# A change to a kernel

A Trainium2 kernel in Tile. Each change is traced through the code before it is run; then its result is given, and at the end why.

## The inputs

From the reference program:

~~~python
D_MODEL = 1024
BATCH = 1
SEQ = 256
DEPTH = 2
N_HEADS = 16
HEAD_DIM = D_MODEL // N_HEADS
N_KV_GROUPS = 4
HEADS_PER_GROUP = N_HEADS // N_KV_GROUPS
N_BRANCH = 3
CMP_LEN = 32
CMP_STRIDE = 16
CMP_HIDDEN = 4 * HEAD_DIM
SLC_LEN = 64
SLC_TOP_N = 16
WINDOW = 512
Q_BLOCK = 64
D_FF = 2816
CONV_WIDTH = 3
RMS_EPS = 1e-6
NEG_INF = -1e30
FORCE_SCORE = 1e30
kernel_name = "yoco_shortconv_nsa_macaron_trunk"
_drawn_inputs = setup_inputs
def setup_inputs(seed: int = 0) -> dict:
    key = jax.random.key(seed)
    ks = jax.random.split(key, 20)
    f32 = jnp.float32
    D = D_MODEL
    n_a = DEPTH // 2
    n_b = DEPTH - n_a
    kv_cols = N_BRANCH * 2 * N_KV_GROUPS * HEAD_DIM
    def dense(k, shape, fan_in):
        return jax.random.normal(k, shape, f32) * fan_in ** -0.5
    def small(k, shape, s):
        return jax.random.normal(k, shape, f32) * s
    return {
        "x": jax.random.normal(ks[0], (BATCH, SEQ, D), f32),
        "c": jax.random.normal(ks[1], (BATCH, D), f32),
        "ada_w": dense(ks[2], (DEPTH, D, 9 * D), D),
        "ada_b": small(ks[3], (DEPTH, 9 * D), 0.01),
        "norm_g": 1.0 + small(ks[4], (DEPTH, 3, 2, D), 0.05),
        "ffn_w_in": dense(ks[5], (DEPTH, 2, D, 2 * D_FF), D),
        "ffn_w_out": dense(ks[6], (DEPTH, 2, D_FF, D), D_FF),
        "a_w_in": dense(ks[7], (n_a, D, 3 * D), D),
        "a_conv": dense(ks[8], (n_a, CONV_WIDTH, D), CONV_WIDTH),
        "a_w_out": dense(ks[9], (n_a, D, D), D),
        "kv_norm_g": 1.0 + small(ks[10], (D,), 0.05),
        "kv_ada_w": dense(ks[11], (D, 2 * D), D),
        "kv_ada_b": small(ks[12], (2 * D,), 0.01),
        "kv_w": dense(ks[13], (D, kv_cols), D),
        "cmp_pos": small(ks[14], (2, CMP_LEN, HEAD_DIM), 0.1),
        "cmp_w1": dense(ks[15], (2, CMP_LEN * HEAD_DIM, CMP_HIDDEN), CMP_LEN * HEAD_DIM),
        "cmp_w2": dense(ks[16], (2, CMP_HIDDEN, HEAD_DIM), CMP_HIDDEN),
        "b_w_in": dense(ks[17], (n_b, D, N_HEADS * HEAD_DIM + N_BRANCH * N_HEADS), D),
        "b_w_out": dense(ks[18], (n_b, N_HEADS * HEAD_DIM, D), N_HEADS * HEAD_DIM),
    }
def setup_inputs(seed=0):
    import zlib
    import numpy as np
    out = dict(_drawn_inputs(seed))
    spreads = {}
    factors = {'ada_b': 2.838, 'kv_norm_g': 3.079, 'kv_ada_b': 8.0, 'cmp_pos': 9.158}
    for name, (base, spread) in spreads.items():
        noise = np.random.default_rng([zlib.crc32(name.encode()), seed]).standard_normal(out[name].shape)
        drawn = base * np.exp(spread * noise) if base else spread * noise
        out[name] = jnp.asarray(drawn.astype(out[name].dtype))
    for name, factor in factors.items():
        out[name] = (out[name] * factor).astype(out[name].dtype)
    return out
~~~

## The kernel

This version passes the check below. Parts that the changes do not touch are left out, as marked.

~~~python
from contextlib import ExitStack
import numpy as np
import concourse.bass as bass
import concourse.tile as tile
from concourse import mybir
from concourse._compat import with_exitstack
F32 = mybir.dt.float32
F32R = mybir.dt.float32r
AF = mybir.ActivationFunctionType
OP = mybir.AluOpType
AX = mybir.AxisListType
D = 1024
S = 256
KC = 8
FC = 22
NH = 16
EPS = 1e-6
ADA = [(1, 0, 2), (4, 3, 5), (7, 6, 8), (19, 18, None), (10, 9, 11), (13, 12, 14), (16, 15, 17)]
class Trunk:
    RAW = 3
    UNITS = 6
    GEM = 3
    G_FFN = (1.5, 1.5, 1.5, 0.45)
    G_CONV = 0.75
    G_KV = 1.25
    G_ATT = 1.5
    def __init__(self, ctx, tc, aps):
        self.tc, self.nc, self.a = tc, tc.nc, aps
        self.const = ctx.enter_context(tc.tile_pool(name="const", bufs=1))
        self.wp = ctx.enter_context(tc.tile_pool(name="wp", bufs=1))
        self.tmp = ctx.enter_context(tc.tile_pool(name="tmp", bufs=2))
        self.ps = ctx.enter_context(tc.tile_pool(name="ps", bufs=1, space=bass.MemoryType.PSUM))
        self.gp = ctx.enter_context(tc.tile_pool(name="gp", bufs=1))
        self.big = ctx.enter_context(ExitStack())
        ctx.enter_context(tc.manual_schedule())
    def quarter(self):
        return self.wp.tile([128, 1024], F32, name="quarter", bufs=5)
    def swap(self, name):
        self.big.close()
        self.pool = self.big.enter_context(self.tc.tile_pool(name=name, bufs=1))
        return self.pool
    def w_init(self):
        a = self.a
        p = self.plan = []
        def half(name, src, h, pool="A"):
            p.append((src, [(*name, 2 * h + i) for i in range(2)], pool, 1024))
        def wi(n, b, h, pool="A"):
            half(("wi", n, b), a["wi"][n, b, h], h, pool)
        def wo(n, b):
            p.append((a["wo"][n, b], [("wo", n, b, i) for i in range(2)], "B", 1024))
        def ffn(n, late, pools="AAAB"):
            if not late:
                for i in range(4):
                    wi(n, i // 2, i % 2, pools[i])
                wo(n, 0)
                wi(n, 2, 0)
                wi(n, 2, 1)
            for b in range(2, 10):
                wi(n, b + 1, 0)
                if late and b == 2:
                    wo(n, 0)
                wo(n, b - 1)
                wi(n, b + 1, 1)
            wo(n, 9)
            wo(n, 10)
        def cv(j, h, pool="A"):
            half(("cv", j), a["cv"][j, h], h, pool)
        wi(0, 2, 0), wi(0, 2, 1)
        ffn(0, True)
        for j in range(6):
            cv(j, 0)
# ... lines 72 to 75 left out
        half(("ao",), a["ao"][3], 3)
        ffn(1, False, "ABAA")
        for h in range(2):
            half(("vv",), a["vv"][h], h)
        for h in range(2):
            half(("kk",), a["kk"][h], h, "AB"[h])
        for i in range(2):
            half(("kw", i), a["kw"][i], 0, "B")
        ffn(2, False, "AABA")
        for h in range(2):
            half(("q0",), a["q0"][h], h)
        p.append((a["bg"], [("bg", 0)], "A", 384))
        p.extend((a["w1"][i], [], None, 2048) for i in range(4))
        for i in range(2):
            half(("q1", i), a["q1"][i], 0)
        for i in range(4):
            half(("bo",), a["bo"][i], i, "AAAB"[i])
        ffn(3, False, "BAAA")
        self.units = [(i, u) for i, q in enumerate(p) for u in range(len(q[1]))]
        self.whole = [i for i, q in enumerate(p) if not q[1]]
        self.raw, self.spl = {}, {}
        self.n_dma = self.n_spl = 0
    def w_dma(self, upto):
        while self.n_dma < min(upto, len(self.plan)):
            src, keys, _, n = self.plan[self.n_dma]
            t = self.wp.tile([128, 2048], F32, name="raw", bufs=self.RAW)
            w = n * max(len(keys), 1)
            self.nc.sync.dma_start(t[:, :w], src)
            self.raw[self.n_dma] = t
            self.n_dma += 1
    def fwd(self, n, g=0.0):
        nc = self.nc
        todo = []
        for i, u in self.units[self.n_spl:self.n_spl + n]:
            keys, pool, w = self.plan[i][1:]
            self.w_dma(i + 1)
            raw = self.raw[i][:, u * w:u * w + w]
            pl, bufs, tag = (self.wp, self.UNITS, "A") if pool == "A" else (self.pool, 4, "B")
            hi = pl.tile([128, 1024], F32R, name="whi" + tag, bufs=bufs)
            lo = pl.tile([128, 1024], F32R, name="wlo" + tag, bufs=bufs)
            nc.scalar.activation(hi[:, :w], raw, AF.Copy)
            self.spl[keys[u]] = (hi, lo)
            todo.append((i, u == len(keys) - 1, hi[:, :w], lo[:, :w], raw))
            self.n_spl += 1
        for i, last, hi, lo, raw in todo:
            self.pump(g / len(todo))
            nc.vector.tensor_sub(lo, raw, hi.bitcast(F32))
            if last:
                self.raw.pop(i)
                self.w_dma(i + 1 + self.RAW)
        if not todo:
            self.pump(g)
    def w_whole(self):
        i = self.whole.pop(0)
        self.w_dma(i + 1)
        def free():
            self.raw.pop(i)
            self.w_dma(i + 1 + self.RAW)
        return self.raw[i], free
    def unit(self, *key):
        while key not in self.spl:
            self.fwd(1)
        return self.spl[key]
    def g_init(self):
        o = []
        for sc, sh, gt in ADA:
            o += [(m, k) for k in range(KC) for m in (sc, sh)]
            if gt is not None:
                o += [(gt, k) for k in range(KC)]
        self.g_order = o
        self.g_raw = {}
        self.n_gd = self.n_g = 0
        self.credit = 0.0
        self.g_count = dict.fromkeys(range(20), 0)
        self.g_done = set()
    def g_dma(self, upto):
        while self.n_gd < min(upto, len(self.g_order)):
            i = self.n_gd % 11
            if self.n_gd < 16 and i < 8:
                t = self.pool.tile([128, D], F32R, name="whiB" if i < 4 else "wloB", bufs=4).bitcast(F32)
            else:
                t = self.gp.tile([128, D], F32, name="graw", bufs=self.GEM)
            self.nc.sync.dma_start(t, self.a["ada"][self.n_gd])
            self.g_raw[self.n_gd] = t
            self.n_gd += 1
# ... lines 161 to 166 left out
        self.nc.vector.scalar_tensor_tensor(w, w, 1.0, self.sc, op0=OP.mult, op1=OP.mult,
                                            accum_out=self.mod[:, m, k:k + 1])
# ... lines 169 to 190 left out
    def g_need(self, m):
        while m not in self.g_done:
            self.g_step()
    def pump(self, rate):
        self.credit += rate
        while self.credit >= 1:
            self.g_step()
            self.credit -= 1
    def bank(self, name="in"):
        return self.ps.tile([128, 512], F32, name=name, bufs=2)
    def mm3(self, out, xh, xl, wh, wl, start, stop):
        mm = self.nc.tensor.matmul
        mm(out, xh, wh, start=start, stop=False, skip_group_check=True)
        mm(out, xh, wl, start=False, stop=False, skip_group_check=True)
        mm(out, xl, wh, start=False, stop=stop, skip_group_check=True)
    def prod(self, name, t, o=None, us=range(4)):
        o = o or self.bank()
        ts = slice(t * 128, t * 128 + 128)
        for u in us:
            wh, wl = self.unit(*name, u)
            for k in (2 * u, 2 * u + 1):
                sl = slice(k % 2 * 512, k % 2 * 512 + 512)
                self.mm3(o, self.hx[:, k, 0, ts], self.hx[:, k, 1, ts], wh[:, sl], wl[:, sl], k == 0, k == KC - 1)
            if t:
                self.spl.pop((*name, u))
        return o
    def prod_out(self, t, rows, first, last, each=None):
        ts = slice(t * 128, t * 128 + 128)
        if first:
            self.y[t] = [self.ps.tile([128, 512], F32, name="y", bufs=4) for _ in range(2)]
        un = [self.unit(*key) for _, key in rows]
        for c in range(2):
            sl = slice(c * 512, c * 512 + 512)
            for i, (h, _) in enumerate(rows):
                self.mm3(self.y[t][c], h[:, 0, ts], h[:, 1, ts], un[i][0][:, sl], un[i][1][:, sl],
                         first and i == 0, last and i == len(rows) - 1)
            if each:
                each(c)
        if t:
            for _, key in rows:
                self.spl.pop(key)
    def turned(self, src, n):
        o = self.bank("tr")
        for i in range(n):
            self.nc.tensor.transpose(o[:, i * 128:i * 128 + 128], src[:, i * 128:i * 128 + 128], self.ident)
        return o[:, :n * 128].rearrange("p (n t) -> p n t", n=n)
    def hilo(self, h, src):
        self.nc.scalar.activation(h[0], src, AF.Copy)
        self.nc.vector.tensor_sub(h[1], src, h[0].bitcast(F32))
    def row_of(self, m):
        self.g_need(m)
        for c in range(2):
            o = self.bank("tr")
            for i in range(4):
                self.nc.tensor.transpose(o[:, i * 128:i * 128 + 128],
                                         self.mod[:, m, 4 * c + i:4 * c + i + 1].to_broadcast([128, 128]), self.ident)
            self.nc.scalar.activation(self.G[:, c * 512:c * 512 + 512], o, AF.Copy)
    def squares(self, src, name, c):
        nc = self.nc
        if c == 0:
            self.st = {**getattr(self, "st", {}), name: self.tmp.tile([128, 4], F32, name="st" + name)}
        s = self.st[name]
        nc.scalar.activation(self.tmp.tile([128, 512], F32, name="junk", bufs=1), src, AF.Square, scale=1.0 / 32,
                             accum_out=s[:, c:c + 1])
        add = lambda o, x, y, op=OP.add: nc.gpsimd.tensor_tensor(o, x, y, op=op)
        if c == 0:
            add(s[:, 2:3], s[:, 0:1], self.eps)
# ... lines 258 to 261 left out
    def mean_y(self, t, c):
        self.r[t] = self.squares(self.y[t][c], "y%d" % t, c)
    def gated(self, t, c):
        sl = slice(c * 512, c * 512 + 512)
        self.nc.vector.tensor_mul(self.Z[:, t, sl], self.y[t][c], self.G[:, sl])
    def post_x(self, t, c):
        sl = slice(c * 512, c * 512 + 512)
        x = self.X[:, t, sl]
        self.nc.vector.scalar_tensor_tensor(x, self.Z[:, t, sl], self.r[t], x, op0=OP.mult, op1=OP.add)
    def mean_x(self, t, c):
        self.r2[t] = self.squares(self.X[:, t, c * 512:c * 512 + 512], "x%d" % t, c)
    def normed(self, t, c):
        sl = slice(c * 512, c * 512 + 512)
        self.nc.vector.tensor_scalar(self.Z[:, t, sl], self.X[:, t, sl], self.r2[t], None, op0=OP.mult)
    def h_turned(self, t):
        return [self.turned(self.Z[:, t, c * 512:c * 512 + 512], 4) for c in range(2)]
    def h_split(self, t, p, ma, mb, between={}):
        nc = self.nc
        ts = slice(t * 128, t * 128 + 128)
        a, b = self.mod[:, ma, :], self.mod[:, mb, :]
        hi, lo = self.hx[:, :, 0, ts], self.hx[:, :, 1, ts]
        h = [self.tmp.tile([128, 4, 128], F32, name="h32") for _ in range(2)]
        for k in range(4):
            nc.scalar.activation(h[0][:, k, :], p[0][:, k, :], AF.Identity, bias=b[:, k:k + 1], scale=a[:, k:k + 1])
            nc.scalar.activation(hi[:, k, :], h[0][:, k, :], AF.Copy)
            if k == 0:
                nc.vector.tensor_mul(h[1], p[1], a[:, 4:8, None].to_broadcast([128, 4, 128]))
            nc.vector.tensor_sub(lo[:, k, :], h[0][:, k, :], hi[:, k, :].bitcast(F32))
            if k == 0:
                nc.vector.tensor_add(h[1], h[1], b[:, 4:8, None].to_broadcast([128, 4, 128]))
            if k in between:
                between[k]()
        nc.scalar.activation(hi[:, 4:8, :], h[1], AF.Copy)
        nc.vector.tensor_sub(lo[:, 4:8, :], h[1], hi[:, 4:8, :].bitcast(F32))
    def turn_over(self, rows, ma, mb, first, mid=None, more=(1, 2)):
        self.g_need(ma)
        self.g_need(mb)
        def each0(c):
            if c == 0 and mid:
                mid()
            self.mean_y(0, c)
            self.gated(0, c)
        def each1(c):
            if c == 0:
                for i in range(2):
                    self.post_x(0, i)
                    self.mean_x(0, i)
                self.gated(1, 0)
                self.mean_y(1, 0)
        self.prod_out(0, rows, False, True, each0)
        self.prod_out(1, rows, False, True, each1)
        self.normed(0, 0)
        self.normed(0, 1)
        self.mean_y(1, 1)
        self.gated(1, 1)
        P = lambda f, *a: lambda: f(*a)
        self.h_split(0, self.h_turned(0), ma, mb, {1: P(self.post_x, 1, 0), 2: P(self.post_x, 1, 1)})
        for i in range(2):
            self.mean_x(1, i)
        first[0]()
        self.fwd(more[0])
        self.normed(1, 0)
        self.normed(1, 1)
        self.fwd(more[1])
        first[1]()
        p = self.h_turned(1)
        first[2]()
        self.h_split(1, p, ma, mb)
        first[3]()
    def ffn_pool(self):
        self.swap("fp")
    def H_tile(self):
        return self.pool.tile([128, 2, 2, S], F32R, name="H", bufs=4)
    def evac_in(self, o):
        nc = self.nc
        sg = self.tmp.tile([128, 256], F32, name="sg")
        ht = self.tmp.tile([128, 256], F32, name="ht", bufs=4)
        nc.scalar.activation(sg, o[:, 0:256], AF.Silu)
        nc.vector.tensor_mul(ht, o[:, 256:512], sg)
        return ht
    def turn_in(self, ht, H, t):
        ts = slice(t * 128, t * 128 + 128)
        o = self.turned(ht, 2)
        return lambda: self.hilo((H[:, :, 0, ts], H[:, :, 1, ts]), o)
    def rows(self, n, b):
        return [(self.Hs[b][:, i], ("wo", n, b, i)) for i in range(2)]
    def pair(self, name, evac):
        o = {}
        def p0():
            o[0] = self.prod((*name, 0), 0)
        def p1():
            evac(0, 0, o.pop(0))
            o[1] = self.prod((*name, 1), 0, None, range(1))
        def p2():
            self.prod((*name, 1), 0, o[1], range(1, 4))
        def p3():
            evac(1, 0, o.pop(1))
        return p0, p1, p2, p3
    def ffn_first(self, n):
        self.ht = {}
        return self.pair(("wi", n), lambda b, t, o: self.ht.__setitem__((b, t), self.evac_in(o)))
    def ffn_head(self, n):
        ht = self.ht
        H = self.Hs = {b: self.H_tile() for b in range(2)}
        o = self.prod(("wi", n, 0), 1)
        self.fwd(2)
        for b in range(2):
            self.turn_in(ht[b, 0], H[b], 0)()
        ht[0, 1] = self.evac_in(o)
        o = self.prod(("wi", n, 1), 1)
        self.fwd(2)
        self.turn_in(ht[0, 1], H[0], 1)()
        ht[1, 1] = self.evac_in(o)
        self.y = [None, None]
        self.prod_out(0, self.rows(n, 0), True, False)
        self.fwd(2)
        self.turn_in(ht[1, 1], H[1], 1)()
        self.prod_out(1, self.rows(n, 0), True, False)
    def ffn(self, n, mg, nxt, first=None):
        g = self.G_FFN[n]
        Hs = self.Hs
        wait = [1]
        if first is not None:
            wait = [0, 1]
            self.y = [None, None]
        new = first is not None
        for b in range(2, 11):
            last = b == 10
            o = self.prod(("wi", n, b), 0) if first is None else first
            first = None
            self.fwd(3 if last else 2, g)
            h0 = self.evac_in(o)
            o = self.prod(("wi", n, b), 1)
            self.fwd(3 if last else 2 * len(wait), g)
            h1 = self.evac_in(o)
            H = Hs[b] = self.H_tile()
            self.turn_in(h0, H, 0)()
            if last:
                self.fwd(3)
                return nxt(self.rows(n, 9) + self.rows(n, 10), lambda: self.turn_in(h1, H, 1)())
            for i, q in enumerate(wait):
                self.prod_out(0, self.rows(n, q), new and i == 0, False)
            e = self.turn_in(h1, H, 1)
            self.fwd(1, g / 2)
            e()
            self.fwd(1, g / 2)
            for i, q in enumerate(wait):
                self.prod_out(1, self.rows(n, q), new and i == 0, False)
                Hs.pop(q)
            new = False
            wait = [b]
            if b == 7:
                self.row_of(mg)
    def conv_first(self):
        nc = self.nc
        y1 = self.Z.rearrange("p t c -> p (t c)").rearrange("p (k t) -> p k t", k=KC)
        V = {}
        Hs = self.Hs = {}
        zero = self.tmp.tile([128, 16], F32, name="zero", bufs=1)[:, 0:2]
        nc.vector.memset(zero, 0.0)
        then = self.then = {}
        def evac(j, t, o):
            ts = slice(t * 128, t * 128 + 128)
            q, p = divmod(j, 3)
            if p < 2:
                cs = self.tmp.tile([128, 256], F32, name="sg")
                vt = self.tmp.tile([128, 256], F32, name="ht", bufs=4)
                nc.scalar.activation(cs, o[:, 0:256], AF.Copy)
                nc.vector.tensor_mul(vt, o[:, 256:512], cs)
                def f():
                    tr = self.turned(vt, 2)
                    if t == 0:
                        V[j] = self.quarter()[:, :2 * (2 + S)].rearrange("p (i t) -> p i t", i=2)
                        nc.vector.tensor_copy(V[j][:, :, 0:2], zero[:, None, :].to_broadcast([128, 2, 2]))
                    v = V[j]
                    nc.scalar.activation(v[:, :, 2 + t * 128:130 + t * 128], tr, AF.Copy)
                    if t:
                        for i in range(2):
# ... lines 440 to 446 left out
            else:
                bm = self.quarter()
                bs, m = bm[:, :512], bm[:, 512:].rearrange("p (i t) -> p i t", i=4)
                nc.scalar.activation(bs, o, AF.Copy)
                def f():
                    tr = self.turned(bs, 4)
                    nc.vector.tensor_mul(m, tr, y1[:, 4 * q:4 * q + 4, ts])
                    for i in range(2):
                        if t == 0:
                            Hs[2 * q + i] = self.H_tile()
                        H = Hs[2 * q + i]
                        self.hilo((H[:, :, 0, ts], H[:, :, 1, ts]), m[:, 2 * i:2 * i + 2, :])
# ... lines 459 to 461 left out
    def conv(self, nxt):
        g = self.G_CONV
        Hs, evac, then = self.Hs, self.evac, self.then
        self.y = [None, None]
        o = self.prod(("cv", 0), 1)
        self.fwd(2, g)
        then[0, 0]()
        then[1, 0]()
        evac(0, 1, o)
        o = self.prod(("cv", 1), 1)
        self.fwd(2, g)
        then[0, 1]()
        evac(1, 1, o)
        for j in range(2, 6):
            o = self.prod(("cv", j), 0)
            self.fwd(3 if j in (2, 3) else 2, g)
            then[j - 1, 1]()
            evac(j, 0, o)
            o = self.prod(("cv", j), 1)
            self.fwd(3 if j in (2, 3) else 2, g)
            then[j, 0]()
            evac(j, 1, o)
            if j == 4:
                self.row_of(5)
        rows = lambda a, b: [(Hs[k // 2][:, k % 2], ("ao", k)) for k in range(a, b)]
        self.prod_out(0, rows(0, 4), True, False)
        self.fwd(2, g)
        then[5, 1]()
        self.prod_out(1, rows(0, 4), True, False)
        self.fwd(2)
        return nxt(rows(4, 8), None)
    def proj(self, name):
        o = self.bank().rearrange("p (c t) -> p c t", c=2)
        mm = self.nc.tensor.matmul
        for u in range(2):
            wh, wl = self.unit(*name, u)
            for k in range(4 * u, 4 * u + 4):
                for c in range(2):
                    sl = slice((k % 4 * 2 + c) * 128, (k % 4 * 2 + c) * 128 + 128)
                    hh, hl = self.hx[:, k, 0, :], self.hx[:, k, 1, :]
                    self.mm3(o[:, c, :], wh[:, sl], wl[:, sl], hh, hl, k == 0 and c == 0, k == KC - 1)
            self.spl.pop((*name, u))
        return o
    def kv_evac(self, b, t, o):
        nc = self.nc
        if b == 0:
            nc.scalar.activation(self.VN[:, t], o.rearrange("p (b k) -> p b k", b=2), AF.Copy)
            return
        ks = self.tmp.tile([128, 4, 128], F32, name="h32")
        nc.scalar.activation(ks.rearrange("p n t -> p (n t)"), o, AF.Copy)
        def f():
            tr = self.turned(ks.rearrange("p n t -> p (n t)"), 4)
            nc.scalar.activation(self.KT[:, :, :, t * 128:t * 128 + 128], tr.rearrange("p (b a) t -> p b a t", b=2),
                                 AF.Copy)
        self.then[t] = f
    def kv_first(self):
        v = lambda t, **k: t.rearrange("p (a b c) -> p a b c", **k)
        self.KT = v(self.quarter(), a=2, b=2)
        self.VN = v(self.quarter(), a=2, b=2)
        self.BD = self.quarter().rearrange("p (a b) -> p a b", a=8)
        self.KC = self.const.tile([128, 2, 32], F32, name="KC")
        self.then = {}
        o = {}
        def p0():
            o[0] = self.prod(("vv",), 0)
        def p1():
            self.kv_evac(0, 0, o[0])
            o[1] = self.prod(("kk",), 0, None, range(1))
        def p2():
            self.prod(("kk",), 0, o[1], range(1, 4))
        def p3():
            self.kv_evac(1, 0, o[1])
        return p0, p1, p2, p3
    def kv_block(self, e):
        nc = self.nc
        b = self.proj(("kw", e))
        self.fwd(2)
        T2 = self.H_tile().rearrange("p a b t -> p (a b) t").bitcast(F32)
        kc = self.BD[:, 4 * e:4 * e + 4].rearrange("p (a b) n -> p a (b n)", a=2)
# ... lines 541 to 546 left out
        return T2
    def kv_side(self, first):
        g = self.G_KV
        T2 = [self.kv_block(0)]
        self.then[0]()
        self.pump(g)
        o = self.prod(("vv",), 1)
        self.fwd(2)
        self.kv_evac(0, 1, o)
        self.pump(g)
        T2.append(self.kv_block(1))
        self.g_need(10)
        self.g_need(9)
        p = self.h_turned(0)
        o = self.prod(("kk",), 1)
        self.h_split(0, p, 10, 9)
        self.fwd(2)
        self.kv_evac(1, 1, o)
        first[0]()
        self.fwd(2)
        self.then[1]()
        p = self.h_turned(1)
        first[1]()
        self.h_split(1, p, 10, 9)
        first[2]()
        first[3]()
        self.bT = [self.blocks_of(e, T2[e]) for e in range(2)]
    def blocks_of(self, e, T2):
        bT = self.quarter()[:, :960].rearrange("p (j g n) -> p j g n", j=16, g=4)
        for g in range(4):
            src = T2[:, g, :]
            ov = bass.AP(tensor=src.tensor, offset=src.offset, ap=[list(src.ap[0]), [2, 16], [16, 15]])
            self.nc.vector.tensor_add(bT[:, :, g, :], ov, self.pos[:, e, :, None].to_broadcast([128, 16, 15]))
        return bT
    def compress(self, e):
# ... lines 582 to 591 left out
        def then():
            hd = self.pool.tile([128, S], F32, name="hd", bufs=2)
            nc.scalar.activation(hd[:60], o[:60], AF.Gelu_apprx_tanh)
            self.hid[e] = hd
        return then
    def cmp_hidden(self):
        nc = self.nc
        self.hT = []
        for e in range(2):
            o = self.bank("tr")[:, :120].rearrange("p (i n) -> p i n", i=2)
            for i in range(2):
                nc.tensor.transpose(o[:, i, :], self.hid[e][:60, i * 128:i * 128 + 128], self.ident[:60, :60])
            t = self.pool.tile([128, 2, 60], F32, name="hT", bufs=2)
            nc.vector.tensor_copy(t, o)
            self.hT.append(t)
    def cmp_keys(self):
# ... lines 608 to 617 left out
        for a in range(2):
            rep = self.pool.tile([128, 2, 4, 32], F32, name="rep", bufs=2)
# ... lines 620 to 625 left out
    def cmp_values(self):
        nc = self.nc
        vp = self.bank("tr")[:, :128].rearrange("p (a d) -> p a d", a=2)
        for a in range(2):
            for i in range(2):
                nc.tensor.matmul(vp[:, a, :], self.rep[a][:, i].rearrange("p c n -> p (c n)"), self.w2[:, i, 128:192],
                                 start=a == 0 and i == 0, stop=a == 1 and i == 1, skip_group_check=True)
        for a in range(2):
            nc.vector.tensor_mul(self.BD[:, 4 * a:4 * a + 4].rearrange("p c (h d) -> p (c h) d", h=2),
                                 vp[:, a, None, :].to_broadcast([128, 8, 64]),
                                 self.rmask[:, :, None].to_broadcast([128, 8, 64]))
    def att_pool(self):
        nc = self.nc
        ap = self.swap("ap")
        self.cst = cs = ap.tile([128, self.a["cst"].shape[1]], F32, name="cst")
        nc.sync.dma_start(cs, self.a["cst"])
        self.w2 = ap.tile([128, 2, 192], F32, name="w2")
# ... lines 643 to 647 left out
        self.Q = ap.tile([128, KC, S], F32, name="q")
        self.G3 = ap.tile([128, 2, 3, 16], F32, name="G3")
        self.hid = {}
    def q_evac(self, t, o):
        qs = self.pool.tile([128, 512], F32, name="qs", bufs=2)
        self.nc.scalar.activation(qs, o, AF.Copy, scale=-0.125)
        def then():
            tr = self.turned(qs, 4)
            self.nc.scalar.activation(self.Q[:, 0:4, t * 128:t * 128 + 128], tr, AF.Copy)
        return then
    def q_first(self):
        o = {}
        def p0():
            o[0] = self.prod(("q0",), 0)
        def p1():
            self.att_pool()
            o[1] = self.q_evac(0, o[0])
            o[2] = self.compress(0)
            self.pump(2)
        def p2():
            o[3] = self.compress(1)
        def p3():
            o[2]()
            o[3]()
            self.pump(3)
            self.then = o[1]
        return p0, p1, p2, p3
    def q_half(self, i, u):
        if u == 0:
            self.qo = self.bank().rearrange("p (c t) -> p c t", c=2)
        wh, wl = self.unit("q1", i - 2, u)
        for k in range(4 * u, 4 * u + 4):
            for c in range(2):
                sl = slice((k % 4 * 2 + c) * 128, (k % 4 * 2 + c) * 128 + 128)
                self.mm3(self.qo[:, c, :], wh[:, sl], wl[:, sl], self.hx[:, k, 0, :], self.hx[:, k, 1, :],
                         k == 0 and c == 0, k == KC - 1)
        self.spl.pop(("q1", i - 2, u))
        if u:
            self.nc.scalar.activation(self.Q[:, 2 * i:2 * i + 2, :], self.qo, AF.Copy, scale=-0.125)
    def gates(self):
# ... lines 688 to 694 left out
        g = self.pool.tile([128, S], F32, name="gt")
        nc.scalar.activation(g[:48], o, AF.Copy)
        def then():
            o = self.bank("tr")[:, :96].rearrange("p (t h) -> p t h", t=2)
            for t in range(2):
                nc.tensor.transpose(o[:, t, :], g[:48, t * 128:t * 128 + 128], self.ident[:48, :48])
            gv = self.G3.rearrange("p t b h -> p t (b h)")
            nc.scalar.activation(gv, o, AF.Exp, scale=-1.0)
            nc.vector.tensor_scalar(gv, gv, 1.0, None, op0=OP.add)
            nc.vector.reciprocal(gv, gv)
        return then
    def cmp_scores(self, a):
        nc = self.nc
        self.co = self.bank()[:, :S].rearrange("p (t c n) -> p t c n", t=2, c=4)
        for t in range(2):
            for c in range(4):
                nc.tensor.matmul(self.co[:, t, c, :], self.Q[:, 4 * a + c, t * 128:t * 128 + 128], self.KC[:, a, :],
                                 start=t == 0 and c == 0, stop=t == 1 and c == 3, skip_group_check=True)
    def cmp_soft(self, a):
        nc = self.nc
        sf = self.small[:, 2, :]
        s = sf.rearrange("p (a b) -> p a b", a=16)
        nc.vector.tensor_sub(sf, self.biasc[:, a * S:a * S + S], self.co.rearrange("p t c n -> p (t c n)"))
        m = self.pool.tile([128, 16], F32, name="cm", bufs=2)
        l = self.pool.tile([128, 16], F32, name="cl", bufs=2)
        nc.vector.tensor_reduce(m, s, axis=AX.X, op=OP.max)
        nc.vector.tensor_sub(s, s, m[:, :, None].to_broadcast([128, 16, 16]))
        nc.scalar.activation(sf, sf, AF.Exp)
        return lambda: self.cmp_norm(a, sf, s, m, l)
    def cmp_norm(self, a, sf, s, m, l):
        nc = self.nc
        nc.vector.tensor_reduce(l, s, axis=AX.X, op=OP.add)
        nc.vector.tensor_scalar(l, l, 1e-30, None, op0=OP.max)
        nc.vector.reciprocal(m, l)
        nc.vector.tensor_mul(l.rearrange("p (t c) -> p t c", t=2), m.rearrange("p (t c) -> p t c", t=2),
                             self.G3[:, :, 0, 8 * a:8 * a + 8])
        for t in range(2):
            nc.vector.tensor_scalar(l[:, 8 * t:8 * t + 8], l[:, 8 * t:8 * t + 8], self.someok[:, t:t + 1], None, op0=OP.mult)
        nc.vector.tensor_mul(s, s, l[:, :, None].to_broadcast([128, 16, 16]))
        self.cp = sf
    def cmp_trans(self, a):
        if a == 0:
            self.PcT = self.pool.tile([128, 2, S], F32, name="PcT")
        self.nc.scalar.activation(self.PcT[:, a, :].rearrange("p (n t) -> p n t", n=2), self.turned(self.cp, 2), AF.Copy)
    def heads(self):
# ... lines 740 to 744 left out
        def scores(i):
            c, h = divmod(i, 2)
            p = slice(64 * h, 64 * h + 64)
            s1, s0 = (self.ps.tile([128, 512], F32, name="y", bufs=4)[:, :n].rearrange("p (b k) -> p b k", b=2)
                      for n in (512, 256))
            for br in range(2):
                mm(s1[:, br, :], self.Q[p, c, 128:256], self.KT[p, br, c // 4, :], start=br == 0, stop=br == 1,
                   skip_group_check=True)
            for br in range(2):
                mm(s0[:, br, :], self.Q[p, c, 0:128], self.KT[p, br, c // 4, 0:128], start=br == 0, stop=br == 1,
                   skip_group_check=True)
            st[i] = (s0, s1)
        p3 = ap.tile([128, 512], F32, name="p3")
        self.small = ap.tile([128, 3, S], F32, name="small")
        def p_of(i):
            if i % 4 < 2:
                p = zb[:, i % 4 * 768:i % 4 * 768 + 768]
                p0, p1 = p[:, 512:], p[:, :512]
            else:
                p0 = self.small[:, i % 2, :]
                p1 = zb[:, 1536:] if i % 4 == 2 else p3
            return p0.rearrange("p (b k) -> p b k", b=2), p1.rearrange("p (b k) -> p b k", b=2)
        def bias(i):
            c, h = divmod(i, 2)
            head = (2 * (c // 4) + h) * 4 + c % 4
            st["b", i] = ap.tile([128, S], F32, name="bias", bufs=5)
            nc.scalar.activation(st["b", i], self.dist, AF.Copy, scale=2.0 ** (-8.0 * (head + 1) / NH))
        def soft_a(i):
            s0, s1 = st.pop(i)
            bs = st.pop(("b", i))
            mn = ap.tile([128, 2, 2], F32, name="mn", bufs=4)
            l = ap.tile([128, 2, 2], F32, name="ml", bufs=4)
            p0, p1 = p_of(i)
            for t, (s, p, b) in enumerate(((s0, p0, bs[:, 128:]), (s1, p1, bs))):
                for br in range(2):
                    nc.vector.tensor_tensor_reduce(p[:, br, :], s[:, br, :], b, 1.0, 3e38, OP.add, OP.min, mn[:, t, br:br + 1])
                    nc.scalar.activation(p[:, br, :], p[:, br, :], AF.Exp, bias=mn[:, t, br:br + 1], scale=-1.0,
                                         accum_out=l[:, t, br:br + 1])
            st[i] = (p0, p1, l)
        def soft_b(i):
            p0, p1, l = st[i]
            w = ap.tile([128, 2, 2], F32, name="mw", bufs=4)
            nc.vector.reciprocal(w, l)
            nc.vector.tensor_mul(w, w, self.G3[:, :, 1:3, i])
            for t, p in enumerate((p0, p1)):
                for br in range(2):
                    nc.vector.tensor_scalar(p[:, br, :], p[:, br, :], w[:, t, br:br + 1], None, op0=OP.mult)
        def trans(i):
            p0, p1, _ = st.pop(i)
            T = ap.tile([128, 2, 384], F32, name="T", bufs=3)
            for br in range(2):
                o = self.bank("tr")[:, :384]
                nc.tensor.transpose(o[:, 0:128], p0[:, br, :], self.ident)
                nc.tensor.transpose(o[:, 128:256], p1[:, br, 0:128], self.ident)
                nc.tensor.transpose(o[:, 256:384], p1[:, br, 128:256], self.ident)
                nc.scalar.activation(T[:, br, :], o, AF.Copy)
            st[i] = T
        def pv(c):
            o = self.bank()[:, :S]
            T = [st.pop(2 * c + h) for h in range(2)]
            for br in range(2):
                for n, at in ((0, 0), (1, 128)):
                    for h in range(2):
                        g = 2 * (c // 4) + h
                        mm(o[64 * h:64 * h + 64, at:], self.VN[:, n, br, g * 64:g * 64 + 64],
                           T[h][:, br, 2 * at:256 + at], start=br == 0 and n == 0, stop=False, skip_group_check=True)
            mm(o, self.BD[:, c, :], self.PcT[:, c // 4, :], start=False, stop=True, skip_group_check=True)
            return c, o
        def evac_hi(c, o):
            nc.scalar.activation(self.hx[:, c, 0, :], o, AF.Copy)
        def evac_lo(c, o):
            nc.vector.tensor_sub(self.hx[:, c, 1, :], o, self.hx[:, c, 0, :].bitcast(F32))
# ... lines 817 to 829 left out
        soft_a(2)
        done = fin = None
        for i in range(NH):
            if done:
                evac_hi(*done)
            trans(i)
            if i in (2, 3):
                self.q_half(3, i - 2)
            if i in (2, 9):
                self.cmp_trans(i // 9)
            if i + 1 < NH:
                soft_b(i + 1)
            if i + 3 < NH:
                soft_a(i + 3)
            if done:
                evac_lo(*done)
                done = None
            if i in (0, 6):
                fin = self.cmp_soft(i // 6)
            if i + 4 < NH:
                bias(i + 4)
            if i in (0, 7):
                fin()
            if i and i % 2 == 0:
                done = pv(i // 2 - 1)
            if i == 4:
                self.cmp_scores(1)
            if i + 4 < NH:
                scores(i + 4)
            if i < 4 or i in (12, 14):
                self.fwd(1)
        done = pv(NH // 2 - 1)
        evac_hi(*done)
        evac_lo(*done)
    def nsa(self, nxt):
        g = self.G_ATT
        o = self.prod(("q0",), 1)
        self.then()
        self.cmp_hidden()
        then = self.q_evac(1, o)
        gates = self.gates()
        self.cmp_keys()
        then()
        gates()
        self.cmp_values()
        self.fwd(2)
        self.heads()
        self.y = [None, None]
        self.ffn_pool()
        self.row_of(14)
        rows = lambda a, b: [(self.hx[:, k], ("bo", k)) for k in range(a, b)]
        self.prod_out(0, rows(0, 4), True, False)
        self.fwd(4, g)
        self.prod_out(1, rows(0, 4), True, False)
        self.fwd(2, 2 * g)
        return nxt(rows(4, 8), None)
    def end(self, rows, mid):
        nc = self.nc
        def out(t, c):
            tr = self.turned(self.X[:, t, c * 512:c * 512 + 512], 4)
            o = self.tmp.tile([128, 4, 128], F32, name="h32")
            if c:
                nc.vector.tensor_copy(o, tr)
            else:
                nc.scalar.activation(o, tr, AF.Copy)
            nc.sync.dma_start(self.a["out"][:, 4 * c:4 * c + 4, t * 128:t * 128 + 128], o)
        def each0(c):
            if c == 0:
                mid()
            self.mean_y(0, c)
            self.gated(0, c)
        def each1(c):
            if c == 0:
                self.post_x(0, 0)
                self.post_x(0, 1)
            self.mean_y(1, c)
            self.gated(1, c)
        self.prod_out(0, rows, False, True, each0)
        self.prod_out(1, rows, False, True, each1)
        for t in range(2):
            for c in range(2):
                if t:
                    self.post_x(1, c)
                out(t, c)
    def start(self):
        nc, a, c = self.nc, self.a, self.const
        self.X = c.tile([128, 2, D], F32, name="x")
        self.Z = c.tile([128, 2, D], F32, name="z")
        self.hx = c.tile([128, KC, 2, S], F32R, name="hx")
        self.G = c.tile([128, D], F32, name="g")
        self.sc = self.gp.tile([128, D], F32, name="sc")
        self.mod = c.tile([128, 20, 8], F32, name="mod")
        self.eps = c.tile([128, 1], F32, name="eps")
        self.mhalf = c.tile([128, 16], F32, name="mhalf")[:, 0:1]
        sm = c.tile([128, a["sm"].shape[1]], F32, name="sm")
        self.ident = sm[:, 320:448]
        self.r, self.r2 = [None, None], [None, None]
        cc = a["c"]
        nc.sync.dma_start(self.sc, bass.AP(tensor=cc.tensor, offset=cc.offset, ap=[[0, 128], [1, D]]))
        for t in range(2):
            nc.sync.dma_start(self.X[:, t], a["x"][:, t])
        nc.sync.dma_start(sm, a["sm"])
        wf = []
        raw = []
        self.g_dma(2)
        for k in range(KC):
            if k < KC - 1:
                self.g_dma(2 * k + 4)
            if k >= 6:
                w = self.quarter()
            else:
                if k % 2 == 0:
                    raw.append(self.wp.tile([128, 2048], F32, name="raw", bufs=self.RAW))
                w = raw[-1][:, k % 2 * 1024:k % 2 * 1024 + 1024]
            nc.sync.dma_start(w, a["wf"][k])
            wf.append(w)
        self.w_dma(3)
        self.modb = sm[:, 0:160].rearrange("p (m k) -> p m k", m=20)
        self.ng = sm[:, 160:256].rearrange("p (l s e k) -> p l s e k", l=2, s=3, e=2)
        self.kvg = sm[:, 256:264]
        self.cw = sm[:, 264:288].rearrange("p (t k) -> p t k", t=3)
        self.pos = sm[:, 288:320].rearrange("p (e j) -> p e j", e=2)
        nc.vector.memset(self.eps, EPS)
        nc.vector.memset(self.mhalf, -0.5)
        nc.scalar.activation(self.sc, self.sc, AF.Silu)
        one = c.tile([128, KC], F32, name="one")
        nc.vector.tensor_scalar(one, self.modb[:, 1, :], 1.0, None, op0=OP.add)
        for t in range(2):
            for h in range(2):
                self.r2[t] = self.squares(self.X[:, t, h * 512:h * 512 + 512], "x%d" % t, h)
        for t in range(2):
            for h in range(2):
                self.normed(t, h)
        xT = [self.ps.tile([128, 512], F32, name="y", bufs=4) for _ in range(4)]
        for t in range(2):
            for k in range(KC):
                at = k % 2 * 256 + t * 128
                nc.tensor.transpose(xT[k // 2][:, at:at + 128], self.Z[:, t, k * 128:k * 128 + 128], self.ident)
        wave = [[self.bank("tr" if b else "in") for _ in range(2)] for b in range(2)]
        for k in range(KC):
            self.g_step()
# ... lines 971 to 975 left out
            h = self.tmp.tile([128, 4, 128], F32, name="h32").rearrange("p n t -> p (n t)")[:, :S]
# ... lines 977 to 980 left out
            for b in range(2):
                for t in range(2):
                    nc.tensor.matmul(wave[b][t], h[:, t * 128:t * 128 + 128], wf[k][:, b * 512:b * 512 + 512],
                                     start=k == 0, stop=k == KC - 1, skip_group_check=True)
        self.g_done |= {0, 1}
        self.g_dma(16 + self.GEM)
        self.Hs = {b: self.H_tile() for b in range(2)}
        ht = {}
        for t in range(2):
            self.fwd(2)
            for b in range(2):
                ht[b, t] = self.evac_in(wave[b][t])
        first = self.prod(("wi", 0, 2), 0)
        for b in range(2):
            for t in range(2):
                self.turn_in(ht[b, t], self.Hs[b], t)()
        return first
    def run(self):
        self.w_init()
        self.g_init()
        self.ffn_pool()
        first = self.start()
        def over(first, ma, mb, **more):
            return lambda rows, mid: self.turn_over(rows, ma, mb, first(), mid, **more)
        self.ffn(0, 2, over(self.conv_first, 4, 3), first)
        self.conv(over(lambda: self.ffn_first(1), 7, 6, more=(2, 2)))
        self.ffn_head(1)
        self.ffn(1, 8, over(self.kv_first, 19, 18, more=(1, 4)))
        self.kv_side(self.ffn_first(2))
        self.ffn_head(2)
        self.ffn(2, 11, over(self.q_first, 13, 12, more=(0, 0)))
        self.nsa(over(lambda: self.ffn_first(3), 16, 15, more=(2, 2)))
        self.ffn_head(3)
        self.ffn(3, 17, self.end)
@with_exitstack
def trunk_kernel(ctx, tc, aps):
    t = Trunk(ctx, tc, aps)
    t.run()
    t.big.close()
def lay(inp):
# ... lines 1021 to 1027 left out
    steps = []
    for sc, sh, gt in ADA:
        steps += [ada[m, k] for k in range(KC) for m in (sc, sh)]
        if gt is not None:
            steps += [ada[gt, k] for k in range(KC)]
    r["ada"] = np.stack(steps)
# ... lines 1034 to 1037 left out
    def cols512(w, parts):
        v = w.reshape(2, 4, 128, -1).transpose(0, 2, 1, 3)
        return ca(np.stack([np.concatenate([v[..., o:o + n] for o, n in p], -1) for p in parts])).reshape(len(parts), 2, 128, 2048)
    def cols256(w, pairs):
        v = w.reshape(KC, 128, -1).transpose(1, 0, 2)
        return ca(np.stack([np.concatenate([v[:, :, o:o + 128] for o in p], -1) for p in pairs])).reshape(len(pairs), 128, 2048)
    def rows2(w):
        return ca(w.reshape(-1, 2, 128, D).transpose(0, 2, 1, 3)).reshape(-1, 128, 2 * D)
    F = FC * 128
# ... lines 1047 to 1049 left out
    r["wf"] = ca(v.transpose(1, 3, 2, 0, 4)).reshape(KC, 128, 1024)
    r["wo"] = rows2(f["ffn_w_out"].reshape(-1, D)).reshape(4, 11, 128, 2 * D)
    aw = f["a_w_in"][0]
    cu = [((D + p * 256, 256), (2 * D + p * 256, 256)) for p in range(4)]
# ... lines 1054 to 1090 left out
def kernel(**inputs):
    import concourse.bacc as bacc
    from concourse.bass_utils import run_bass_kernel_spmd
    arrays = {f"in_{n}_dram": v for n, v in lay(inputs).items()}
    nc = bacc.Bacc("TRN2", target_bir_lowering=False, num_devices=1)
    aps = {n[3:-5]: nc.dram_tensor(n, v.shape, mybir.dt.from_np(v.dtype), kind="ExternalInput").ap()
           for n, v in arrays.items()}
    aps["out"] = nc.dram_tensor("out_0_dram", (128, KC, S), F32, kind="ExternalOutput").ap()
# ... lines 1099 to 1104 left out
~~~

## The check

Each version is built for the chip and then run in the instruction-level simulator with its race detector on. The run must end, and the outputs must be finite and agree with the reference within bounds. A version can fail by a data race, a semaphore race, a deadlock, NaN or inf, wrong values, a read of memory that it has not written, or a refusal by the build. The simulator fills memory that was never written with NaN and refuses most reads of bytes that still belong to an earlier tile. Tile gives a tile its slot at its first write; tiles of one tag take their slots in the order in which the code first writes them, while other ready work may be reordered; a deadlock over slots is found when the kernel is built.

## Change 1, to the kernel above

~~~diff
--- before.py
+++ after.py
@@ -20,10 +20,10 @@
     RAW = 3
     UNITS = 6
     GEM = 3
-    G_FFN = (1.5, 1.5, 1.5, 0.45)
-    G_CONV = 0.75
+    G_FFN = (1.65, 1.65, 1.6, 0.45)
+    G_CONV = 1.25
     G_KV = 1.25
-    G_ATT = 1.5
+    G_ATT = 1.0
     def __init__(self, ctx, tc, aps):
         self.tc, self.nc, self.a = tc, tc.nc, aps
         self.const = ctx.enter_context(tc.tile_pool(name="const", bufs=1))
@@ -47,7 +47,7 @@
         def wi(n, b, h, pool="A"):
             half(("wi", n, b), a["wi"][n, b, h], h, pool)
         def wo(n, b):
-            p.append((a["wo"][n, b], [("wo", n, b, i) for i in range(2)], "B", 1024))
+            p.append((a["wo"][n, b], [("wo", n, b, i) for i in range(2)], "A" if b == 10 else "B", 1024))
         def ffn(n, late, pools="AAAB"):
             if not late:
                 for i in range(4):
@@ -293,7 +293,7 @@
                 between[k]()
         nc.scalar.activation(hi[:, 4:8, :], h[1], AF.Copy)
         nc.vector.tensor_sub(lo[:, 4:8, :], h[1], hi[:, 4:8, :].bitcast(F32))
-    def turn_over(self, rows, ma, mb, first, mid=None, more=(1, 2)):
+    def turn_over(self, rows, late, ma, mb, first, mid=None, more=(2, 2)):
         self.g_need(ma)
         self.g_need(mb)
         def each0(c):
@@ -309,7 +309,7 @@
                 self.gated(1, 0)
                 self.mean_y(1, 0)
         self.prod_out(0, rows, False, True, each0)
-        self.prod_out(1, rows, False, True, each1)
+        self.prod_out(1, late + rows, False, True, each1)
         self.normed(0, 0)
         self.normed(0, 1)
         self.mean_y(1, 1)
@@ -378,7 +378,7 @@
         self.turn_in(ht[1, 1], H[1], 1)()
         self.prod_out(1, self.rows(n, 0), True, False)
     def ffn(self, n, mg, nxt, first=None):
-        g = self.G_FFN[n]
+        rate = self.G_FFN[n]
         Hs = self.Hs
         wait = [1]
         if first is not None:
@@ -387,6 +387,7 @@
         new = first is not None
         for b in range(2, 11):
             last = b == 10
+            g = 0 if last or first is not None else rate
             o = self.prod(("wi", n, b), 0) if first is None else first
             first = None
             self.fwd(3 if last else 2, g)
@@ -397,8 +398,8 @@
             H = Hs[b] = self.H_tile()
             self.turn_in(h0, H, 0)()
             if last:
-                self.fwd(3)
-                return nxt(self.rows(n, 9) + self.rows(n, 10), lambda: self.turn_in(h1, H, 1)())
+                self.fwd(2)
+                return nxt(self.rows(n, 9) + self.rows(n, 10), self.rows(n, 8), lambda: self.turn_in(h1, H, 1)())
             for i, q in enumerate(wait):
                 self.prod_out(0, self.rows(n, q), new and i == 0, False)
             e = self.turn_in(h1, H, 1)
@@ -406,8 +407,9 @@
             e()
             self.fwd(1, g / 2)
             for i, q in enumerate(wait):
-                self.prod_out(1, self.rows(n, q), new and i == 0, False)
-                Hs.pop(q)
+                if q < 8:
+                    self.prod_out(1, self.rows(n, q), new and i == 0, False)
+                    Hs.pop(q)
             new = False
             wait = [b]
             if b == 7:
@@ -487,9 +489,9 @@
         self.prod_out(0, rows(0, 4), True, False)
         self.fwd(2, g)
         then[5, 1]()
-        self.prod_out(1, rows(0, 4), True, False)
+        self.prod_out(1, rows(0, 3), True, False)
         self.fwd(2)
-        return nxt(rows(4, 8), None)
+        return nxt(rows(4, 8), rows(3, 4), None)
     def proj(self, name):
         o = self.bank().rearrange("p (c t) -> p c t", c=2)
         mm = self.nc.tensor.matmul
@@ -839,31 +841,32 @@
                 self.cmp_trans(i // 9)
             if i + 1 < NH:
                 soft_b(i + 1)
+            if i in (1, 6):
+                fin()
             if i + 3 < NH:
                 soft_a(i + 3)
             if done:
                 evac_lo(*done)
                 done = None
-            if i in (0, 6):
-                fin = self.cmp_soft(i // 6)
+            if i in (0, 5):
+                fin = self.cmp_soft(i // 5)
             if i + 4 < NH:
                 bias(i + 4)
-            if i in (0, 7):
-                fin()
             if i and i % 2 == 0:
                 done = pv(i // 2 - 1)
             if i == 4:
                 self.cmp_scores(1)
             if i + 4 < NH:
                 scores(i + 4)
-            if i < 4 or i in (12, 14):
-                self.fwd(1)
+            if i in (3, 13, 14):
+                self.fwd(2 if i == 14 else 1)
         done = pv(NH // 2 - 1)
         evac_hi(*done)
         evac_lo(*done)
     def nsa(self, nxt):
         g = self.G_ATT
         o = self.prod(("q0",), 1)
+        self.fwd(3)
         self.then()
         self.cmp_hidden()
         then = self.q_evac(1, o)
@@ -880,10 +883,10 @@
         rows = lambda a, b: [(self.hx[:, k], ("bo", k)) for k in range(a, b)]
         self.prod_out(0, rows(0, 4), True, False)
         self.fwd(4, g)
-        self.prod_out(1, rows(0, 4), True, False)
-        self.fwd(2, 2 * g)
-        return nxt(rows(4, 8), None)
-    def end(self, rows, mid):
+        self.prod_out(1, rows(0, 3), True, False)
+        self.fwd(4, 2 * g)
+        return nxt(rows(4, 8), rows(3, 4), None)
+    def end(self, rows, late, mid):
         nc = self.nc
         def out(t, c):
             tr = self.turned(self.X[:, t, c * 512:c * 512 + 512], 4)
@@ -905,7 +908,7 @@
             self.mean_y(1, c)
             self.gated(1, c)
         self.prod_out(0, rows, False, True, each0)
-        self.prod_out(1, rows, False, True, each1)
+        self.prod_out(1, late + rows, False, True, each1)
         for t in range(2):
             for c in range(2):
                 if t:
@@ -925,7 +928,8 @@
         self.ident = sm[:, 320:448]
         self.r, self.r2 = [None, None], [None, None]
         cc = a["c"]
-        nc.sync.dma_start(self.sc, bass.AP(tensor=cc.tensor, offset=cc.offset, ap=[[0, 128], [1, D]]))
+        cr = self.quarter()[0:1, :]
+        nc.sync.dma_start(cr, bass.AP(tensor=cc.tensor, offset=cc.offset, ap=[[0, 1], [1, D]]))
         for t in range(2):
             nc.sync.dma_start(self.X[:, t], a["x"][:, t])
         nc.sync.dma_start(sm, a["sm"])
@@ -951,7 +955,13 @@
         self.pos = sm[:, 288:320].rearrange("p (e j) -> p e j", e=2)
         nc.vector.memset(self.eps, EPS)
         nc.vector.memset(self.mhalf, -0.5)
-        nc.scalar.activation(self.sc, self.sc, AF.Silu)
+        ones = self.tmp.tile([128, 256], F32, name="sg")[0:1, 0:128]
+        nc.vector.memset(ones, 1.0)
+        for h in range(2):
+            o = self.bank("tr")
+            sl = slice(h * 512, h * 512 + 512)
+            nc.tensor.matmul(o, ones, cr[:, sl], start=True, stop=True)
+            nc.scalar.activation(self.sc[:, sl], o, AF.Silu)
         one = c.tile([128, KC], F32, name="one")
         nc.vector.tensor_scalar(one, self.modb[:, 1, :], 1.0, None, op0=OP.add)
         for t in range(2):
@@ -1001,11 +1011,11 @@
         self.ffn_pool()
         first = self.start()
         def over(first, ma, mb, **more):
-            return lambda rows, mid: self.turn_over(rows, ma, mb, first(), mid, **more)
+            return lambda rows, late, mid: self.turn_over(rows, late, ma, mb, first(), mid, **more)
         self.ffn(0, 2, over(self.conv_first, 4, 3), first)
         self.conv(over(lambda: self.ffn_first(1), 7, 6, more=(2, 2)))
         self.ffn_head(1)
-        self.ffn(1, 8, over(self.kv_first, 19, 18, more=(1, 4)))
+        self.ffn(1, 8, over(self.kv_first, 19, 18, more=(2, 4)))
         self.kv_side(self.ffn_first(2))
         self.ffn_head(2)
         self.ffn(2, 11, over(self.q_first, 13, 12, more=(0, 0)))
~~~

### Trace

1. The diff in order.
- Rates `G_FFN`, `G_CONV`, `G_ATT`: how many `g_step` calls `pump` makes.
- `wo(n,10)`: tag B (4 slots) becomes tag A (6 slots).
- `turn_over` and `end`: take `late` rows and prepend them to the t=1 product. Default `more` is (2,2).
- `ffn`: g is 0 in the last trip and in the trip that starts with `first`; the tail `fwd(3)` becomes `fwd(2)`; the t=1 product of block 8 is deferred, which keeps `Hs[8]` and its two units.
- `conv`: row 3 deferred.
- `heads`: `cmp_soft`, `fin` and `fwd` move.
- `nsa`: a new `fwd(3)`, row 3 deferred, `fwd(4, 2*g)`.
- `start`: `c` is loaded into one row of a `quarter`, broadcast by a matmul with `ones` into "tr" banks, then Silu into `sc`.
- `run`: lambdas take `late`; `more` for kv is (2,4).

2. Rates. `g_order` holds 6·24 + 16 = 160 steps. `g_done |= {0, 1}` and `g_dma(2*k+4)` point to 16 steps in `start` (lines left out). New sum: ffn(0) has seven trips of 3·1.65 = 34.65, reaching 50.65; conv adds 11·1.25, 64.4; ffn(1) adds 24·1.65, 104.0; kv 2.5; ffn(2) 38.4, 144.9; `q_first` 5; nsa 3, 152.9; ffn(3) 10.8, 163.7. Does stepping past 160 matter? The old rates give about 165.9, so the passing kernel already calls `g_step` past the end more often. Too few steps cannot hurt, because `g_need` precedes every `row_of` and `h_split` use.

3. Slots in ffn(0). The plan gives, per trip, wi(b+1,0), wo(b-1), wi(b+1,1).
- b=2: `fwd(2)` makes A 4+2=6; `prod(...,1)` pops four, A=2; `fwd(4)` loads wo0 and wo1, B=4; two `fwd(1)` give A=4; `prod_out(1)` empties B.
- b=5: A 6, 2, then wo4 gives B=2, A=4, B=0.
- b=9: A 6, 2, wo8 gives B=2, A=4; `if q < 8` is false, so B stays 2 and `Hs[8]` stays.
- b=10: `fwd(3)` loads wo9 and the first unit of wo10: B=4, A=5. `prod(...,1)` pops wi10, A=1. `fwd(3)` gives wo10's second unit and two of cv0, A=4. `fwd(2)` loads the rest of cv0.
The pool of cv half 1 lies partly in left-out lines. The old code at this point held wo9 and wo10 in B (4) and also forwarded all of cv0 plus one unit of cv1; with B full and the t=1 product dependent on a later `hilo`, a B pool there would already have stalled it. On that reading cv0 is in A: A=6, exactly full, B=4, exactly full. No write outruns its slots.

4. In `turn_over`, `prod_out(1, late + rows, ...)` calls `self.unit("wo", n, 8, i)`; those keys were never popped, so no refetch occurs. It pops wo8, wo9 and wo10: B=0, A=4. Then `fwd(2)` and `fwd(2)` bring cv1; the total through here is 8+4=12 units, as 9+3 was before. For ffn(1), 8+(2+4) matches 9+(1+4): kk half 0 makes A=6, kk half 1 and kw 0 make B=4.

5. Is a partial sum lost by the deferral? For block 8, `new` is long False, so t=1 started with an earlier block. In conv, `prod_out(1, rows(0, 3), True, False)` starts the bank and row 3 joins later with `first=False`; `last` still falls on the final row. The sum's order changes only by position. The t=1 banks `self.y[1]` are read only by `each1` and later, so the total is complete.

6. Does `H` (4 slots) suffice? Live at the tail: H8, H9, H10. Conv's own `H_tile` and kv's `T2` are first written after the t=1 product. For nsa the late row is `self.hx[:, 3]`; `h_split`, which overwrites `hx`, is emitted after both products, and Tile orders that write after the read.

7. conv's tail: 8 units from `turn_over` plus 28 in conv is 36; cv and ao take 32, so the last `fwd(2)` loads wi(1,0,1), pool B. ao pools are partly left out. Could ao3 be holding a B slot that this needs? If so, the ACT write waits for row 3's matmuls. Those stand behind `prod_out(0, rows 4..8)`, whose units and H tiles are already loaded, and `mid` is None, so PE needs no later ACT work. It would be a delay, not a cycle.

8. nsa's weights. ffn(2)'s tail now stops after q0; `bg` was previously split there. `bg` therefore holds one of three `raw` slots while `compress` uses w1. After q0, `w_dma` has bg, w1[0], w1[1]. Freeing w1[0] issues w1[2] and w1[3]; the latter waits for w1[1], which compress reads without needing that DMA. The bo half 0 DMA waits likewise for bg, whose release is `fwd(3)`: ACT and VectorE reads with A empty after q0 was popped. A `graw` DMA queued behind only delays VectorE, not the compress matmuls seen through `w_whole`; compress's body is left out. No cycle is found.

9. Counts onward: `fwd(3)` gives bg and q1[0]; `fwd(2)` gives q1[1]; heads' 1+1+2 gives bo0 to bo3, all A, as before. This matters because a B unit there would be put in the `ap` pool; bo6 and bo7 come only after `ffn_pool()`. Then `fwd(4)`: A=6, B=2. Three pops leave A=3; `fwd(4)` takes wi(3,0,0) in B, B=4, and wi(3,0,1), A=5. After the t=1 product A=2, and (2,2) fills A to 6.

10. heads. `cmp_soft(0)` at i=0, `fin` at i=1, `cmp_trans(0)` at i=2 before `pv(0)` reads `PcT`. `cmp_scores(1)` is at i=4, `cmp_soft(1)` at i=5, `fin` at i=6, `cmp_trans(1)` at i=9, `pv(4)` at i=10. `small[:, 2]` is rewritten at i=5, after its transposes at i=2; `p_of` uses only rows 0 and 1 of `small`. `self.co` is now read before `pv(2)` takes its "in" bank at i=6, earlier than before.

11. start. `cr` is written by a DMA on partition 0 and read as `cr[:, sl]`; `ones` is memset over [0:1, 0:128], exactly what is read. With K=1 the product lhsT.T @ rhs is [128,512], one full 2 KiB bank, fp32, `start=True`, both operands starting at partition 0. The Trainium skill's PSUM page allows one bank per matmul and ScalarE reads of PSUM, so Silu into `sc` is legal. Both halves of `sc` are written before `g_step`. Two "tr" banks are released by Silu before `wave` claims them. `quarter` has five slots; cr, wf[6] and wf[7] use three.

12. Nothing found closes against the change. The tightest access is the tail of each ffn, with A at 6 and B at 4; `"A" if b == 10 else "B"` together with `self.fwd(2)` closes it. The residual risk is the left-out pool letters and the raw order around bg. The forecast is a pass.

Verdict before the run: it passes the check (chance of passing: 84 in 100).

### Result

The version passed the check. It also gave the right result on a Trainium2 chip.

## Why change 1 passed

A near version deadlocked:

~~~text
DeadlockException: Deadlock detected!
Tile whiA_1587 (needed by I-1589, InstActivation from kernel.py::116) is waiting for a slot of tag 'whiA' (without tag= or offset=, a tile's tag is its name) of pool 'wp' (bufs=6); all of that tag's slots are held by whiA_1518, whiA_1555, whiA_1558, whiA_1561, whiA_1581, whiA_1584.
Tile raw_1761 (needed by I-1762, InstDMACopy from kernel.py::103) is waiting for a slot of tag 'raw' (without tag= or offset=, a tile's tag is its name) of pool 'wp' (bufs=3); all of that tag's slots are held by raw_1565, raw_1569, raw_1592.
If the tiles on a line above must be live at the same time, raise bufs= for their tag or give some of them another tag.
[cut]
~~~

From that version to this one:

~~~diff
--- before.py
+++ after.py
@@ -294,5 +294,5 @@
         nc.scalar.activation(hi[:, 4:8, :], h[1], AF.Copy)
         nc.vector.tensor_sub(lo[:, 4:8, :], h[1], hi[:, 4:8, :].bitcast(F32))
-    def turn_over(self, rows, late, ma, mb, first, mid=None, more=(1, 2)):
+    def turn_over(self, rows, late, ma, mb, first, mid=None, more=(2, 2)):
         self.g_need(ma)
         self.g_need(mb)
@@ -399,5 +399,5 @@
             self.turn_in(h0, H, 0)()
             if last:
-                self.fwd(3)
+                self.fwd(2)
                 return nxt(self.rows(n, 9) + self.rows(n, 10), self.rows(n, 8), lambda: self.turn_in(h1, H, 1)())
             for i, q in enumerate(wait):
@@ -1016,5 +1016,5 @@
         self.conv(over(lambda: self.ffn_first(1), 7, 6, more=(2, 2)))
         self.ffn_head(1)
-        self.ffn(1, 8, over(self.kv_first, 19, 18, more=(1, 4)))
+        self.ffn(1, 8, over(self.kv_first, 19, 18, more=(2, 4)))
         self.kv_side(self.ffn_first(2))
         self.ffn_head(2)
~~~

The tightest place is the last trip (`b == 10`) of an `ffn`, since the change moves `wo(n, 10)` to tag A, which has six slots. After `prod(("wi", n, 10), 1)` has popped its four units, A holds one `wo10` unit. `fwd(3, g)` adds the other and two of the next layer's, giving A=4. The new `self.fwd(2)` gives A=6, exactly full.

The near version's `self.fwd(3)` asks for a seventh. Its message fits that count: whiA_1518 is from the first `fwd(3, g)`, 1555, 1558 and 1561 from the second, and 1581, 1584 and the waiting 1587 are the three of the tail.

The likely cycle, which the message names only in part: the waiting `InstActivation` is the unit's split on ScalarE. Behind it stands the `hilo` of `mid` (`self.turn_in(h1, H, 1)()`), which writes the second half of block 10's H. The t=1 `prod_out` reads that half, and it is the last reader of the `wo10` units, so no slot comes free.

The rule, from `UNITS = 6` and the message: a unit split before `mid` must find its slot without help from the t=1 product.

The trace in hindsight. Step 3 decided it: A=1, 4, 6 and B=4, the count the near version overran by one. It showed the fit, but it named the t=1 product's dependence on the later `hilo` only for a B unit, not for a seventh A unit.

Step 2's "about 165.9" is false: the old rates give 16+39+8.25+39+2.5+39+5+4.5+11.7 = 164.95; the comparison with 163.7 stands. Step 5's "The sum's order changes only by position" is loose: each t=1 bank adds its rows in the same order as before, and only the place of the late rows in the program moves. Step 12's "the tail of each ffn, with A at 6" is false for `ffn(3)`: the plan ends there, so A=2.

Steps 3 and 7 guessed pools in left-out `w_init` lines; step 8 rested on left-out `compress`. The pass settles that these cause no deadlock.

To carry over. When a change moves weight units to another slot tag, recount that tag at each prefetch issued before the in-order ScalarE work that the slots' last reader needs; one unit too many closes a cycle.
